# A change to a kernel

A Trainium2 kernel in raw Bass. Each change is traced through the code before it is run; then its result is given, and at the end why.

## The inputs

From the reference program:

~~~python
D_MODEL = 2048
BATCH = 1
SEQ = 256
DEPTH = 1
MIX_WIDTH = D_MODEL
GROUP_WIDTH = MIX_WIDTH // 4
HEAD_DIM = 128
N_HEADS_PER_MIXER = GROUP_WIDTH // HEAD_DIM
CHUNK = 128
SHORT_CONV = 3
CONFORMER_CONV = 31
POOL_WINDOWS = (2, 4, 8, 16)
POOL_GROUP = GROUP_WIDTH // len(POOL_WINDOWS)
D_FF = ((8 * D_MODEL // 3 + 255) // 256) * 256
PLE_DIM = 256
EPS = 1e-6
A_COLS = 2 * GROUP_WIDTH
B_COLS = 3 * GROUP_WIDTH
C_COLS = 2 * GROUP_WIDTH
D_COLS = GROUP_WIDTH
IN_COLS = A_COLS + B_COLS + C_COLS + D_COLS
N_MIXERS = 4
N_SWA = (DEPTH + 3) // N_MIXERS
N_RWKV = (DEPTH + 2) // N_MIXERS
N_MLSTM = (DEPTH + 1) // N_MIXERS
N_FOX = DEPTH // N_MIXERS
SWA_HEAD_DIM = 64
SWA_HEADS = D_MODEL // SWA_HEAD_DIM
SWA_KV_HEADS = SWA_HEADS // 8
SWA_GROUP = SWA_HEADS // SWA_KV_HEADS
SWA_WIDTH = SWA_HEADS * SWA_HEAD_DIM
SWA_KV_WIDTH = SWA_KV_HEADS * SWA_HEAD_DIM
SWA_IN = 2 * SWA_WIDTH + 2 * SWA_KV_WIDTH
SWA_WINDOW = 128
SWA_BLOCK = 128
REL_BUCKETS = 32
RWKV_N_MIX = 6
def setup_inputs(seed=0):
    out = dict(first_inputs(seed))
    for name, value in second_inputs(seed + 1).items():
        if name != "x":
            out[name + "_2"] = value
    return out
def setup_inputs(seed=0):
    import zlib
    import numpy as np
    out = dict(_drawn_inputs(seed))
    spreads = {}
    factors = {'sgu_ln_g': 5.931,
     'sgu_ln_b': 8.0,
     'sgu_b': 4.144,
     'cf_conv_b': 4.358,
     'cf_ln_g': 3.477,
     'cf_ln_b': 8.0,
     'norm_ple_g': 7.846,
     'rel_bias_2': 2.821,
     'swa_norm_2': 4.48,
     'swa_q_gain_2': 8.0,
     'swa_k_gain_2': 8.0,
     'swa_sinks_2': 32.509}
    for name, (base, spread) in spreads.items():
        noise = np.random.default_rng([zlib.crc32(name.encode()), seed]).standard_normal(out[name].shape)
        drawn = base * np.exp(spread * noise) if base else spread * noise
        out[name] = __import__('jax').numpy.asarray(drawn.astype(out[name].dtype))
    for name, factor in factors.items():
        out[name] = (out[name] * factor).astype(out[name].dtype)
    return out
~~~

## The kernel

This version passes the check below. Parts that the changes do not touch are left out, as marked.

~~~python
import numpy as np
from contextlib import ExitStack
import concourse.bass as bass
import concourse.mybir as mybir
F32 = mybir.dt.float32
F32R = mybir.dt.float32r
ALU = mybir.AluOpType
ACT = mybir.ActivationFunctionType
AX = mybir.AxisListType.X
P = 128
D = 2048
S = 256
T = S // P
CW = 512
NG = D // CW
KT = D // P
CK = 2
# ... lines 18 to 29 left out
UNITS = [(8, e) for e in "adadaaaa"]
# ... lines 31 to 45 left out
SO_UNIT = len(UNITS)
UNITS += [(8, "d")] * 4
START = [sum(n for n, _ in UNITS[:u]) for u in range(len(UNITS) + 1)]
CHUNKS = START[-1]
PROJ_UNIT, OUT_UNIT = 8, 12
WOVEN = [(0, c) for c in range(6)] + [(1, c) for c in range(6)] + [(0, 6), (0, 7), (1, 6), (1, 7)]
DOWN = WOVEN + [(d, c) for d in (2, 3) for c in range(8)]
TAIL = [(0, c) for c in range(4)] + [(1, c) for c in range(4)] + [(0, 4), (0, 5), (1, 4), (1, 5)]
TAIL += [(d, c) for d in (2, 3) for c in range(6)]
class Block:
    def __init__(self, unit, plan, **at):
        self.unit, self.plan, self.at = unit, plan, at
        self.raw, self.quads = START[unit], [p[1] for p in plan if p[0] == "g"]
        self.loads = []
        for p in plan:
            self.loads += {"n": [p], "g": [p, ("u", p[-1])]}.get(p[0], [])
    def split(self, *p):
        return self.v0 + self.plan.index(p)
    def last(self, role):
        return self.v0 + max(i for i, p in enumerate(self.plan) if p[:2] == ("n", role) or p[0] in ("gts", "u")[role])
def plain(role, *chunks):
    return [("n", role, c) for c in chunks]
def quad(kind, q):
    return [(kind, q)]
PAIR_PLAN = plain(0, 3) + quad("g", 0) + plain(0, 4) + quad("u", 0) + plain(0, 5) + quad("t", 0) + quad("s", 0)
PAIR_PLAN += plain(1, 3) + quad("g", 1) + quad("u", 1) + plain(0, 6, 7) + quad("g", 2) + quad("u", 2)
PAIR_PLAN += quad("t", 1) + quad("s", 1) + quad("t", 2) + quad("s", 2) + plain(1, 4, 5, 6, 7)
DOWN_PLANS = [plain(0, 2, 4) + plain(1, 3) + plain(0, 3) + quad("g", 0) + quad("u", 0) + quad("g", 1) + quad("t", 0)
              + quad("s", 0) + plain(1, 2) + quad("u", 1) + plain(0, 5) + quad("t", 1) + quad("s", 1)
              + plain(1, 4) + plain(0, 7, 6) + plain(1, 7, 6, 5),
              plain(0, 3, 2) + quad("g", 0) + quad("u", 0) + plain(0, 4) + quad("t", 0) + quad("g", 1) + plain(0, 5, 7)
              + quad("u", 1) + quad("s", 0) + plain(1, 5) + quad("t", 1) + quad("s", 1)
              + plain(1, 7, 4, 2) + plain(0, 6) + plain(1, 6, 3)]
PAIR_AT = {0: dict(add=1, m1=17, mix=19, gate=19, silu=20),
           1: dict(hidden=2, turn=5, m1=16, mix=20, gate=20, low=20, silu=21, put=10, fetch=13),
           2: dict(hidden=2, sums=4, turn=7, m1=19, mix=19, gate=19, low=21, silu=21, put=10, fetch=13),
           3: dict(hidden=2, turn=7, m1=15, sums_high=17, mix=20, gate=20, sums_low=21, low=21, silu=21, put=10, fetch=13)}
# ... lines 83 to 93 stand in the diff
    while s < CHUNKS:
        if s not in starts:
            order.append(("n", s, s))
            s += 1
            continue
        b = starts[s]
        b.v0 = len(order)
        for p in b.plan:
            if p[0] == "n":
                order.append(("n", s + b.loads.index(p), None))
            else:
                order.append((p[0], s + b.loads.index(("g", p[1])), s + b.loads.index(("u", p[1]))))
        s += len(b.loads)
    return order
SPLITS = split_order()
OWN = {}
LAST_READ = {}
for _v, (_kind, _a, _b) in enumerate(SPLITS):
    if _kind in "ng":
        OWN[_a] = LAST_READ[_a] = _v
    if _kind == "u":
        OWN[_b] = LAST_READ[_b] = _v
# ... lines 116 to 119 left out
QUADS = [(_a, _b) for _kind, _a, _b in SPLITS if _kind == "u"]
QUAD_BLOCKS = [b for b in BLOCKS if b.quads]
for _n, _block in enumerate(QUAD_BLOCKS):
    _block.no = _n + 1
LAST_CHUNK = {u: OWN[START[u + 1] - 1] + 1 for u in range(len(UNITS))}
# ... lines 125 to 131 stand in the diff
HALVES = "d" + "fx" + "xx" * 3 + "d" + "dx" + "aa" + "xx" + "dd" + "aa" + "xx"
H_MIX, H_X, H_VEC, H_INIT, H_PZ, H_PO, H_CB, H_CN, H_OA = 0, 1, 9, 10, 12, 14, 16, 18, 20
M_HC, M_SC, M_BG = range(3)
H_SWA = len(HALVES)
HALVES += "xx"
H_Q, H_PV = {}, {}
for _v in range(2, 9):
    if _v >= 5:
        H_PV[_v - 5, 2] = len(HALVES); HALVES += "a"
    if 4 <= _v <= 7:
        H_PV[_v - 4, 0] = len(HALVES); HALVES += "a"
    if _v <= 5:
        H_Q[_v - 2] = len(HALVES); HALVES += "aa"
    if 4 <= _v <= 7:
        H_PV[_v - 4, 1] = len(HALVES); HALVES += "a"
T_FFN, T_HID, T_PLE, T_SWA, T_K, T_OG = 0, 4, 15, 19, 22, 23
def low_count(n):
    return n + 1 - (n >= T_K)
ROUNDS = ((0, 0, 8, 1), (1, 0, 4, 2), (1, 4, 4, 2))
ATT = START[SWA_UNIT]
# ... lines 152 to 170 left out
def build(nc, x, p, norm_mix_g, w_in, sgu_ln_g, sgu_ln_b, sgu_w, sgu_b, sc_conv_w, cf_conv_w,
# ... lines 172 to 177 left out
    wpg_v, wpp_v, swi_v, swo_v = map(rows, (w_ple_gate, w_ple_proj, swa_w_in, swa_w_out))
    x_v = x.rearrange("b (t p) n -> p (b t) n", p=P)
    out_v = out.rearrange("b (t p) n -> p (b t) n", p=P)
    parked = nc.dram_tensor("parked", (P, 1024), F32, kind="Internal").ap()
    parked_m = [nc.dram_tensor(f"parked_m{i}", (P, 1024), F32, kind="Internal").ap() for i in range(3)]
    parked_p = [nc.dram_tensor(f"parked_p{i}", (P, 1024), F32, kind="Internal").ap() for i in range(4)]
    with ExitStack() as ctx:
        def sb(name, shape, dt=F32):
            return ctx.enter_context(nc.sbuf_tensor(name, shape, dt))
        def bank(name):
            return ctx.enter_context(nc.psum_tensor(name, [P, 512], F32))
        def sem(name):
            return ctx.enter_context(nc.semaphore(name))
# ... lines 191 to 200 left out
        oh, ol = sb("oh", [P, KT, S], F32R), sb("ol", [P, KT, S], F32R)
# ... lines 202 to 207 left out
        with ExitStack() as first:
            y_sums_hi, y_sums_lo = (first.enter_context(nc.sbuf_tensor(n, [P, TRIPLES, 4, P], F32R))
                                    for n in ("y_sums_hi", "y_sums_lo"))
            h_sums_hi, h_sums_lo = (first.enter_context(nc.sbuf_tensor(n, [P, PAIRS_OF_DOWN, 4, P], F32R))
                                    for n in ("h_sums_hi", "h_sums_lo"))
            h_wide = first.enter_context(nc.sbuf_tensor("h_wide", [P, PAIRS_OF_DOWN, 4, P], F32))
        tile += [sb(f"tile{i}", [P, 1024]) for i in range(4, 8)]
        big = sb("big", [P, D])
        def tok(i):
            return tile[i][:].rearrange("p (t n) -> p t n", t=T)
# ... lines 218 to 234 left out
        rr = sb("rr", [P, T])
# ... lines 236 to 245 left out
        V_CB, V_LG, V_LB, V_SC, V_PS, V_SB, V_Q, V_K = 80, 84, 88, 92, 104, 108, 112, 113
# ... lines 247 to 260 left out
        lo_ready = sem("lo_ready")
        used = sem("used")
# ... lines 263 to 294 left out
        scored = sem("scored")
# ... lines 296 to 298 left out
        og_ready = sem("og_ready")
        last_bank = sem("last_bank")
        last_sums = sem("last_sums")
        blocks_done = sem("blocks_done")
# ... lines 303 to 309 left out
        turned_lo = sem("turned_lo")
# ... lines 311 to 316 left out
        mixed_up = sem("mixed_up")
# ... lines 318 to 322 left out
        h_sums_low = sem("h_sums_low")
        mixed_added = sem("mixed_added")
# ... lines 325 to 328 left out
        def wait_unit(eng, u):
            eng.wait_ge(used, LAST_CHUNK[u])
        def wait_low(eng, v):
            s = SPLITS[v][1]
            if s in POOL_LOW:
                eng.wait_ge(low_by_pool, POOL_LOW.index(s) + 1)
            else:
                eng.wait_ge(lo_ready, v + 1 - sum(1 for i in POOL_LOW if OWN[i] < v))
# ... lines 337 to 340 left out
        def wait_half_left(eng, h):
            n = sum(1 for i in range(h + 1) if taker(i) == taker(h))
            eng.wait_ge(tp_left[taker(h)], n)
# ... lines 344 to 349 left out
        def before(h):
# ... lines 351 to 376 left out
        def turn_buffers(n):
            if n < T_PLE:
                return tile[2][:], tile[3][:]
            if n < T_K:
                i = 2 * ((n - T_PLE) % 2)
                return tile[2 + i][:], tile[3 + i][:]
            if n == T_K:
                return wide[:, 0, 1024:], wide[:, 0, 1024:]
            i = (n - T_OG) % 2
            return tile[(5, 3)[i]][:], tile[(5, 3)[i]][:]
        def bias_of(g):
            return (big, other_bias, third_bias)[g % 3][:].rearrange("p (h n) -> p h n", h=HG)
        out_t = wide[:].rearrange("p t n -> p (t n)").rearrange("p (k n) -> p k n", k=KT)
# ... lines 390 to 400 left out
        block = ctx.enter_context(nc.Block())
        @block.sync
        def _(sp_):
            def load(s, view, k, col):
                if s >= RAW:
                    wait_raw_read(sp_, s - RAW)
                sp_.dma_start(w_raw[:, s % RAW], view[:, bass.ds(k, CK), bass.ds(col, CW)]).then_inc(
                    raw_in[s % RAW], 16)
            def move(n, freed=None):
                if freed is not None:
                    sp_.wait_ge(turned, 64 * n)
                    sp_.wait_ge(turned_lo, low_count(freed))
                put(n)
                fetch(n)
            def put(n):
                sp_.wait_ge(blocks_done, n + 1)
                sp_.dma_start(parked[:, :], turn_buffers(n)[0]).then_inc(blocks_out, 16)
# ... lines 418 to 421 left out
            def fetch(n):
                sp_.wait_ge(blocks_out, 16 * (n + 1))
                from_quarters(turn_buffers(n)[1], parked, turned)
# ... lines 425 to 456 left out
            def load_block(b, of_role, row, col_of_role, n=None):
                for i, p in enumerate(b.loads):
                    role = int(p[0] == "u" or p[:2] == ("n", 1))
# ... lines 460 to 481 left out
            for n, (j, c) in enumerate(DOWN):
                load(START[PLE_UNIT] + n, wpg_v, CK * c, CW * j)
# ... lines 484 to 493 left out
            for s in range(BY_ACT[0]):
                v, c = divmod(s, 8)
                load(ATT + s, swi_v, CK * c, CW * SWA_ORDER[v])
                if s == 4:
                    move(T_SWA + 2, freed=T_SWA)
            put(T_K)
            fetch(T_K)
# ... lines 501 to 504 left out
            put(T_OG)
            fetch_probs(9)
            fetch(T_OG)
            put_probs(10)
            fetch_probs(10)
            put_probs(11)
# ... lines 511 to 526 stand in the diff
            for t in range(T):
                sp_.wait_ge(last_sums, t + 1)
                sp_.dma_start(out_v[:, t, 3 * CW:], resid[:, t, 3 * CW:]).then_inc(stored, 16)
            sp_.wait_ge(stored, 16 * (NG - 1 + T))
        @block.gpsimd
        def _(pool):
# ... lines 533 to 547 left out
            def rsqrt(k, src, n, scale):
                pool.wait_ge(want, k + 1)
                pool.tensor_scalar(eps_ms[:, k, 0:n], src, scale, EPS, ALU.mult, ALU.add).then_inc(eps_done, 1)
# ... lines 551 to 578 left out
            for g in range(4):
# ... lines 580 to 586 left out
                if g == 1:
                    pool.wait_ge(scored, 3)
# ... lines 589 to 593 left out
        def _(act):
            def load(s):
                wait_raw_read(act, s - RAW)
                v, c = divmod(s - ATT, 8)
                col = CW * SWA_ORDER[v]
                act.dma_start(w_raw[:, s % RAW], swi_v[:, CK * c:CK * (c + 1), col:col + CW]).then_inc(raw_in[s % RAW], 16)
            def split(s):
                split_high(OWN[s])
            def split_high(v):
                kind, a, b = SPLITS[v]
                s = b if kind in "ut" else a
                q = QUADS.index((a, b)) if kind != "n" else None
                if kind in "ngu":
                    act.wait_ge(raw_in[s % RAW], 16 * (s // RAW + 1))
                if kind == "t":
                    act.wait_ge(w_sums, 3 * q + 2)
                if kind == "s":
                    act.wait_ge(w_sums, 3 * q + 3)
                if v >= SPL:
                    act.wait_ge(used, v - SPL + 1)
                if kind == "u":
                    act.activation(w_hi[:, v % SPL, 1], w_raw[:, s % RAW, 1], ACT.Copy).then_inc(hi_ready, 1)
                else:
                    act.activation(w_hi[:, v % SPL], w_raw[:, s % RAW], ACT.Copy).then_inc(hi_ready, 1)
            def take(u, dst, func, scale):
                wait_unit(act, u)
                for t in range(T):
                    s_ = scale if isinstance(scale, float) else scale[:, t:t + 1]
                    last = act.activation(dst[:, t], acc[u % 2][t], func, scale=s_)
                last.then_inc(left["a"], 1)
            def high(h, dst, gains=None, halves=2):
                for i in range(halves):
# ... lines 626 to 628 left out
                    else:
                        for k in range(2):
                            last = act.activation(dst[:, 2 * i + k], half_tile(h + i)[:, k], ACT.Copy,
                                                  scale=gains[:, 2 * i + k:2 * i + k + 1])
# ... lines 633 to 653 left out
            def copy(h, dst, scale=1.0):
                for i in range(2):
                    wait_half(act, h + i)
                    act.activation(dst[:, 512 * i:512 * (i + 1)], tp[(h + i) % 2][:], ACT.Copy,
                                   scale=scale).then_inc(tp_left["a"], 1)
# ... lines 659 to 663 left out
            def conv_product(lag):
# ... lines 665 to 667 left out
                if n >= 2:
                    act.wait_ge(conv, 4 * (CONV_CHUNKS.index(BY_PRODUCT[n - 2]) + 1))
# ... lines 670 to 736 left out
            for j in range(NG):
                for c in range(8):
# ... lines 739 to 741 left out
                    if (j, c) == (0, 1):
                        wait_half_left(act, H_PO + 1)
                        for i in range(2):
                            wait_half(act, H_CN + i)
                            for k in range(2):
                                f = 2 * i + k
                                last = act.activation(feat(6)[:, f], half_tile(H_CN + i)[:, k], ACT.Silu,
                                                      bias=vec[:, V_LB + f:V_LB + f + 1],
                                                      scale=vec[:, V_LG + f:V_LG + f + 1])
# ... lines 751 to 784 left out
            def copy_m1(b):
                act.wait_ge(used, b.split("g", b.quads[-1]) + 1)
                act.activation(gates[:, 0], tp[0][:], ACT.Copy).then_inc(m1_copied, 1)
# ... lines 788 to 792 left out
            def h_sums_to_high(r):
                act.wait_ge(h_sums, 4 * r + 4)
                act.activation(h_sums_hi[:], h_wide[:], ACT.Copy).then_inc(h_sums_high, 1)
# ... lines 796 to 872 left out
            def og_high(g):
                act.wait_ge(og_ready, g + 1)
                q = slice(4 * g, 4 * g + 4)
                act.activation(oh[:, q], out_t[:, q], ACT.Copy).then_inc(turned_hi, 1)
            for v in range(9):
                for c in range(8):
# ... lines 879 to 896 left out
                    if (v, c) == (1, 3):
                        act.wait_ge(prod, 2)
                        take(SWA_UNIT, tok(0), ACT.Copy, rr)
# ... lines 900 to 905 left out
                    if c == 3 and 2 <= v <= 5:
                        if v > 2:
                            act.wait_ge(q_squares, v - 2)
                        take(SWA_UNIT + v - 1, tok(1), ACT.Copy, rr)
                    if c == 3 and v >= 6:
                        if v > 6:
                            act.wait_ge(blocks_done, T_OG + v - 6)
                        take(SWA_UNIT + v - 1, tok(1), ACT.Silu, rr)
                    if c == 3 and 5 <= v <= 8:
                        keep_output(v - 5, 1)
                    if c == 4 and 3 <= v <= 6:
                        exp(v - 3, 0)
                    if c == 4 and v >= 7:
# ... lines 919 to 937 stand in the diff
            def step(ins):
                steps[0] += 1
                ins.then_inc(vstep, 1)
                dve.wait_ge(vstep, steps[0])
            def split(s):
                if s not in POOL_LOW:
                    split_low(OWN[s])
            def split_low(v):
                kind, a, b = SPLITS[v]
                s = b if kind in "ut" else a
                dve.wait_ge(hi_ready, v + 1)
                if kind == "u":
                    dve.tensor_tensor(w_lo[:, v % SPL, 1], w_raw[:, s % RAW, 1], w_hi[:, v % SPL, 1].bitcast(F32),
                                      ALU.subtract).then_inc(lo_ready, 1)
                    dve.wait_ge(lo_ready, v + 1)
                    sum_weights(a, b)
                else:
                    dve.tensor_tensor(w_lo[:, v % SPL], w_raw[:, s % RAW], w_hi[:, v % SPL].bitcast(F32),
                                      ALU.subtract).then_inc(lo_ready, 1)
                if v and SPLITS[v - 1][0] == "u":
                    last_sum(*SPLITS[v - 1][1:])
            def sum_weights(a, b):
                q = QUADS.index((a, b))
# ... lines 961 to 965 left out
            def last_sum(a, b):
                q = QUADS.index((a, b))
# ... lines 968 to 970 left out
            def low(h, dst, hi, gains=None, halves=2):
                for i in range(halves):
                    if h + i != H_X:
                        dve.wait_ge(feat_hi, hi_count(h + i))
                    if gains is None:
# ... lines 976 to 983 left out
            def turn(n, src):
                into = turn_buffers(n)[0].rearrange("p (r k t n) -> p k t r n", r=4, k=4, t=T)
                last = dve.transpose(into, src.rearrange("p t (k r n) -> p k t r n", k=4, r=4))
                last.then_inc(blocks_done, 1)
            def turned_low(n, dst, hi, gains=None):
# ... lines 989 to 997 left out
                last.then_inc(turned_lo, 1)
# ... lines 999 to 1007 left out
            def add_resid(u, j):
                wait_unit(dve, u)
                for t in range(T):
                    cols = resid[:, t, CW * j:CW * (j + 1)]
                    last = dve.tensor_tensor(cols, acc[u % 2][t], cols, ALU.add)
                last.then_inc(left["d"], 1)
            def request(k, count):
                dve.wait_ge(squares, count)
                dve.tensor_reduce(ms[:, k, 0:T], ssq[:, {R_X: 0, R_FFN: 1, R_PLE: 2, R_FIN: 3}[k]], AX,
                                  ALU.add).then_inc(want, 1)
# ... lines 1018 to 1020 left out
            def turn_mixed(i, src):
                into = mixed[i % 2].rearrange("p (r k t n) -> p k r t n", r=4, k=4, t=T)
# ... lines 1023 to 1025 left out
            def conv_steps(lag):
                if CONV_CHUNKS[lag] in BY_PRODUCT:
# ... lines 1028 to 1031 left out
                    dve.tensor_tensor(dst, dst, lag_tile[n % 2][:, :, lag:S], ALU.add).then_inc(conv, 4)
                    return
                for f in range(4):
                    dst, (src, w_, bias) = feat(1)[:, f, lag:S], conv_operands(lag, f)
                    if lag == 0:
                        dve.tensor_scalar(dst, src, w_, bias, ALU.mult, ALU.add).then_inc(conv, 1)
                    else:
                        dve.wait_ge(conv, 4 * (lag - 1) + f + 1)
                        dve.scalar_tensor_tensor(dst, src, w_, dst, ALU.mult, ALU.add).then_inc(conv, 1)
            for u in range(8):
                for c in range(8):
# ... lines 1043 to 1045 left out
                    if s == 0:
# ... lines 1047 to 1051 left out
                        dve.wait_ge(x0_high, CK)
# ... lines 1053 to 1211 left out
            def hidden(m):
# ... lines 1213 to 1217 left out
                dve.wait_ge(mixed_up, 3 * b.no)
                dve.tensor_tensor(gates[:, 2:4], acc_pair[(b.unit + 1) % 2][:], gates[:, 2:4], ALU.add).then_inc(left["d"], 1)
# ... lines 1220 to 1230 left out
            def hidden_low(m):
                q = slice(4 * (m % 4), 4 * (m % 4) + 4)
                turned_low(T_HID + m, hl[:, q], hh[:, q])
            def mix(b):
                m5, m6, m7 = tp[1][:], sp[0][:], sp[1][:]
                dve.wait_ge(used, b.v0 + max(b.plan.index(p) for p in b.plan if p[0] == "s") + 1)
                dve.wait_ge(m1_copied, b.no)
                dve.tensor_tensor(gates[:, 2], m6, gates[:, 0], ALU.add).then_inc(mixed_up, 1)
                dve.wait_ge(mixed_up, 3 * b.no - 2)
                dve.tensor_tensor(gates[:, 1], m7, gates[:, 2], ALU.add).then_inc(mixed_up, 1)
                dve.wait_ge(mixed_up, 3 * b.no - 1)
                dve.tensor_tensor(gates[:, 2:4], m5.unsqueeze(1).to_broadcast([P, 2, CW]), gates[:, 1:3][:, ::-1],
                                  ALU.add).then_inc(mixed_up, 1)
            def sum_gate(b):
                wait_unit(dve, b.unit)
                dve.wait_ge(mixed_up, 3 * b.no)
                dve.tensor_tensor(gates[:, 0:2], acc_pair[b.unit % 2][:], gates[:, 0:2], ALU.add).then_inc(left["d"], 1)
                wait_left(dve, b.unit)
                dve.engine_nop().then_inc(gate_sum, 1)
            def columns(d):
                return resid[:, :, CW * d:CW * (d + 1)]
            def add_mixed_gate(b, d):
                dve.wait_ge(mixed_up, 3 * b.no)
                if b.at["bank"] < b.at["mixed_gate"]:
                    wait_left(dve, b.unit)
                dve.tensor_tensor(columns(d), gates[:, 0:2], columns(d), ALU.add).then_inc(mixed_added, 1)
            def add_mixed_up(b, d):
                dve.wait_ge(mixed_up, 3 * b.no)
                dve.tensor_tensor(columns(d), gates[:, 2:4], columns(d), ALU.add).then_inc(mixed_added, 1)
            def add_bank(b, d, after):
                wait_unit(dve, b.unit + d % 2)
# ... lines 1262 to 1269 stand in the diff
                dve.tensor_tensor(s3, a11, a21, ALU.subtract).then_inc(h_sums, 1)
                dve.wait_ge(h_sums, 4 * r + 1)
                dve.tensor_tensor(s2, s1, a11, ALU.subtract).then_inc(h_sums, 1)
                dve.wait_ge(h_sums, 4 * r + 3)
                dve.tensor_tensor(s4, a12, s2, ALU.subtract).then_inc(h_sums, 1)
            def h_sums_to_low(r):
                dve.wait_ge(h_sums_high, r + 1)
                dve.tensor_tensor(h_sums_lo[:], h_wide[:], h_sums_hi[:].bitcast(F32), ALU.subtract).then_inc(h_sums_low, 1)
            def sum_y(i):
# ... lines 1279 to 1282 left out
                if i == 0:
                    k = slice(0, CK * TRIPLES)
                    dve.tensor_tensor(gates[:, 0:TRIPLES].rearrange("p q (k n) -> p (q k) n", k=2), yh[:, k].bitcast(F32),
                                      yl[:, k].bitcast(F32), ALU.add).then_inc(y_sums, 1)
                if i == 1:
                    dve.tensor_tensor(a22, a21, a22, ALU.add).then_inc(y_sums, 1)
# ... lines 1289 to 1294 left out
            def first_pair():
                for c in range(16):
                    split(START[FFN_UNIT] + c)
# ... lines 1298 to 1381 left out
            def add_gated(j):
# ... lines 1383 to 1385 left out
                dve.tensor_tensor(cols, cols, tok(0), ALU.add).then_inc(x1_ready, 1)
# ... lines 1387 to 1406 left out
            def query_stats(g):
                dve.wait_ge(q_squares, g + 1)
                dve.tensor_reduce(ms[:, R_Q + g, :], tile[5][:].rearrange("p (h n) -> p h n", n=HD), AX,
                                  ALU.add).then_inc(want, 1)
            def turn_probs(g, r):
                n = 3 * g + r
                dve.wait_ge(expd, n + 1)
                if n >= 4:
                    wait_half(dve, H_PV[divmod(n - 4, 3)])
                dve.transpose(prob[n % 4][:].rearrange("p (r b n) -> p b r n", r=4, n=32),
                              tile[(2, 6)[n % 2]][:].rearrange("p (b r n) -> p b r n", r=4, n=32)).then_inc(p_blocks, 1)
            def softmax_max(g, r):
# ... lines 1419 to 1434 left out
                last.then_inc(scored, 1)
                dve.wait_ge(scored, n + 1)
# ... lines 1437 to 1440 left out
                dve.tensor_tensor(ssink[:, n, 0:nh], sinks[:, of_group], negm[:, n, 0:nh], ALU.add).then_inc(smax, 1)
# ... lines 1442 to 1448 left out
            def scale_gate(g):
                wait_left(dve, SWA_UNIT + 5 + g)
                by = rden[:, 3 * g:3 * g + 2].unsqueeze(3).to_broadcast([P, T, HG, HD])
                gate_ = tile[1][:].rearrange("p (t h n) -> p t h n", t=T, h=HG)
                dve.tensor_tensor(gate_, gate_, by, ALU.mult).then_inc(gate_scaled, 1)
            def turn_gate(g):
                dve.wait_ge(gate_scaled, g + 1)
                turn(T_OG + g, tok(1))
            def gated(g):
                wait_half_left(dve, H_PV[g, 2])
                dve.wait_ge(turned, 64 * (T_OG + g + 1))
                gate_ = turned_tile(T_OG + g)
                cols = out_t[:, 4 * g:4 * g + 4].rearrange("p k (t q n) -> p k t q n", t=T, q=4)
                for t in range(T):
                    last = dve.tensor_tensor(cols[:, :, t], cols[:, :, t], gate_[:, :, t], ALU.mult)
                last.then_inc(og_ready, 1)
            def og_low(g):
                dve.wait_ge(turned_hi, T_OG + g + 1)
                q = slice(4 * g, 4 * g + 4)
                dve.tensor_tensor(ol[:, q], out_t[:, q], oh[:, q].bitcast(F32), ALU.subtract).then_inc(turned_lo, 1)
            for v in range(9):
                for c in range(8):
# ... lines 1471 to 1488 left out
                    if (v, c) == (1, 2):
                        dve.wait_ge(got, R_SWA + 1)
                        dve.tensor_tensor(rr[:], rs[:, R_FIN, 0:T], rs[:, R_SWA, 0:T], ALU.mult).then_inc(prod, 1)
                    if (v, c) == (2, 0):
# ... lines 1493 to 1495 left out
                        for t in range(T):
                            last = dve.tensor_reduce(ms[:, R_K, 4 * t:4 * t + 4],
                                                     tok(5)[:, t, 0:256].rearrange("p (h n) -> p h n", n=HD), AX, ALU.add)
# ... lines 1499 to 1508 left out
                    if (v, c) == (2, 2):
                        turn(T_K, tok(2))
# ... lines 1511 to 1517 left out
                    if c == 3 and v >= 6:
                        scale_gate(v - 6)
                    if c == 3 and v >= 7:
                        gated(v - 7)
                    if c == 4 and 4 <= v <= 7:
                        turn_probs(v - 4, 2)
                        denominators(v - 4, 2)
                    if c == 4 and v >= 7:
                        og_low(v - 7)
                    if c == 5 and 3 <= v <= 6:
# ... lines 1528 to 1553 stand in the diff
                dve.tensor_tensor(cols, acc[(SO_UNIT + 3) % 2][t], cols, ALU.add).then_inc(last_sums, 1)
        @block.tensor
        def _(pe):
            def chunk(s, u, c, xh, xl, by_bank=None):
                if c == 0 and u >= 2:
                    wait_left(pe, u - 2)
                v = OWN[s]
                wait_low(pe, v)
                n = UNITS[u][0]
                for t in range(T):
                    for k in range(CK):
                        f = CK * c + k
                        dst, tk = acc[u % 2][t], slice(P * t, P * (t + 1))
                        pe.matmul(dst, xh[:, f, tk], w_lo[:, v % SPL, k], start=(f == 0), stop=False)
                        pe.matmul(dst, xh[:, f, tk], w_hi[:, v % SPL, k], start=False, stop=False)
                        last = pe.matmul(dst, xl[:, f, tk], w_hi[:, v % SPL, k], start=False,
                                         stop=(f == CK * n - 1))
                    if by_bank is not None:
                        last.then_inc(by_bank, 1)
                if by_bank is None:
                    last.then_inc(used, 1)
            def free(h):
                if before(h) is not None:
                    wait_half_left(pe, before(h))
# ... lines 1578 to 1610 left out
            def first_chunk(c):
# ... lines 1612 to 1632 left out
                pe.wait_ge(lo_ready, c + 1)
                products(yh, w_lo, False, False)
                wait_half_left(pe, H_X + c)
                products(yl, w_hi, False, True).then_inc(used, 1)
# ... lines 1637 to 1690 left out
            for j in range(NG):
                for c in range(8):
# ... lines 1693 to 1700 left out
                    chunk(START[u] + c, u, c, hh, hl)
                    if (j, c) == (0, 1):
                        pe.wait_ge(oa_ready, 1)
                        to_features(H_OA, tok(5))
            def first_pair():
                for c in range(16):
                    i, k = WOVEN[c]
# ... lines 1708 to 1714 stand in the diff
                            "g": [m1, gate_[0]], "u": [up[0]], "t": [m7, m6], "s": [m5, gate_[1]]}
                left_over = {}
                for p in b.plan:
                    for bank_ in products["n%d" % p[1] if p[0] == "n" else p[0]]:
                        left_over[id(bank_)] = left_over.get(id(bank_), 0) + 1
                begun = set()
                def product(bank_, x_, v, k):
                    left_over[id(bank_)] -= 1
                    pe.matmul(bank_, x_[0], w_lo[:, v % SPL, k], start=id(bank_) not in begun, stop=False)
                    begun.add(id(bank_))
                    pe.matmul(bank_, x_[0], w_hi[:, v % SPL, k], start=False, stop=False)
                    return pe.matmul(bank_, x_[1], w_hi[:, v % SPL, k], start=False, stop=left_over[id(bank_)] == 0)
                def tokens(q, k, t):
                    f, tk = CK * q + k, slice(P * t, P * (t + 1))
                    return xh[:, f, tk], xl[:, f, tk]
                def sums(q, f):
                    return sums_hi[:, q, f], sums_lo[:, q, f]
                firsts = [min(i for i, p in enumerate(b.plan) if p[:2] == ("n", role) or p[0] in ("gts", "u")[role])
                          for role in range(2)]
                first_quad = min(i for i, p in enumerate(b.plan) if p[0] == "g")
                for i, p in enumerate(b.plan):
                    v = b.v0 + i
                    kind, q = p[0], p[-1]
                    before(i, p)
                    for role in range(2):
                        if i == firsts[role]:
                            wait_left(pe, b.unit + role - 2)
                    if i == first_quad and b.no > 1:
                        pe.wait_ge(mixed_up, 3 * (b.no - 1))
                    wait_low(pe, v)
                    if kind == "n":
# ... lines 1746 to 1751 stand in the diff
                    if kind == "u":
                        last = product(up[0], sums(q, 2), v, 1)
                    if kind == "t":
                        product(m7, sums(q, 1), v, 0)
                        last = product(m6, sums(q, 0), v, 1)
# ... lines 1757 to 1763 stand in the diff
                        pe.wait_ge(y_sums_low, 1)
                block(PAIR[m], yh, yl, y_sums_hi, y_sums_lo, before)
            def down(r, e):
                b = DOWNS[r][e]
                late = min(i for i, p in enumerate(b.plan) if p[0] == "n" and p[-1] >= 6)
                def before(i, p):
                    if e == 0 and i == 0:
                        pe.wait_ge(turned_lo, T_HID + 4 * r + 3)
                    if e == 0 and i == late:
                        pe.wait_ge(turned_lo, T_HID + 4 * r + 4)
                    if e == 0 and p == ("g", 0):
                        pe.wait_ge(h_sums_low, r + 1)
                block(b, hh, hl, h_sums_hi, h_sums_lo, before)
# ... lines 1777 to 1784 left out
            for n, (d, c) in enumerate(TAIL):
                if n == 0:
                    pe.wait_ge(turned_lo, T_HID + PAIRS - 1)
                if n == 8:
                    pe.wait_ge(turned_lo, T_HID + PAIRS)
                chunk(START[DOWN_UNIT[2]] + n, DOWN_UNIT[2] + d, c, hh, hl)
            for n, (j, c) in enumerate(DOWN):
                if j == 0 and c in (0, 2, 4, 6):
                    pe.wait_ge(turned_lo, T_PLE + c // 2 + 1)
                chunk(START[PLE_UNIT] + n, PLE_UNIT + j, c, yh, yl)
            def score(g, r):
                n = 3 * g + r
                t, h0, nh, nk = ROUNDS[r]
                if n:
                    pe.wait_ge(scored, n)
# ... lines 1800 to 1824 left out
            for v in range(9):
                for c in range(8):
                    u = SWA_UNIT + v
                    if v == 0 and c in (0, 2, 4):
                        pe.wait_ge(turned_lo, T_SWA + c // 2 + 1)
                    if (v, c) == (0, 6):
                        wait_half_left(pe, H_SWA + 1)
                    chunk(START[u] + c, u, c, hh, hl)
                    if (v, c) == (0, 2):
                        pe.wait_ge(x1_ready, 4)
                        to_features(H_SWA, resid[:, :, 3 * CW:])
# ... lines 1836 to 1842 left out
                        score(v - 3, 2)
                    if c == 4 and 2 <= v <= 5:
                        wait_left(pe, u - 1)
                        to_features(H_Q[v - 2], tok(1))
                    if c == 6 and 2 <= v <= 5:
# ... lines 1848 to 1857 stand in the diff
        "swa_w_in_2", "swa_q_gain_2", "swa_k_gain_2", "swa_sinks_2", "swa_w_out_2"]
def kernel(**inputs):
    import numpy as _np
    import concourse.bacc as _bacc
    from concourse import mybir as _mybir
# ... lines 1863 to 1877 left out
~~~

## The check

Each version is built for the chip and then run in the instruction-level simulator with its race detector on. The run must end, and the outputs must be finite and agree with the reference within bounds. A version can fail by a data race, a semaphore race, a deadlock, NaN or inf, wrong values, a read of memory that it has not written, or a refusal by the build. The simulator fills memory that was never written with NaN and refuses most reads of bytes that still belong to an earlier tile. The race detector takes semaphore waits and drains, with what follows from them, as order. Queue order serves between TensorE's matmuls and transposes, except in the row-tile case below; on another engine it does not order a compute instruction's write after an earlier compute instruction's read, whatever the distance. It also counts as data races, when nothing orders them, two engines on one PSUM bank and 32-partition quadrant, reads included; two matmuls from different row tiles of one tiling mode into one bank and quadrant; and two Pool instructions in which different Q7 cores both read or both write the same 16 partitions, the cores being counted from each operand's start partition. A wait on an engine's compute instruction covers its earlier compute instructions. Most reads of SBUF or PSUM bytes last written under another tensor's name are refused, padding included.

## Change 1, to the kernel above

~~~diff
--- before.py
+++ after.py
@@ -83,11 +83,19 @@
 DOWN_AT = [dict(hidden=1, turn=3, low=13, m1=14, mix=15, mixed_gate=16, bank=18, mixed_up=19, put=9, fetch=11),
            dict(add=1, m1=11, mix=16, mixed_up=17, mixed_gate=19, bank=19)]
 TRIPLES, PAIRS_OF_DOWN = 3, 2
+SO_PLANS = [plain(0, 2, 3) + plain(1, 2, 3) + quad("g", 0) + quad("u", 0) + plain(0, 4) + quad("t", 0) + plain(0, 5)
+            + quad("s", 0) + quad("g", 1) + quad("u", 1) + plain(1, 4) + quad("t", 1) + quad("s", 1)
+            + plain(1, 5) + plain(0, 6, 7) + plain(1, 6, 7),
+            plain(0, 3, 2) + quad("g", 0) + quad("u", 0) + plain(0, 4) + quad("t", 0) + quad("g", 1) + plain(0, 5, 7)
+            + quad("u", 1) + quad("s", 0) + plain(0, 6) + quad("t", 1) + quad("s", 1) + plain(1, 2, 3, 4, 5, 6, 7)]
+SO_AT = [dict(scale=2, turn=4, gated=12, low=13, m1=13, mix=16, mixed_gate=17, mixed_up=18, bank=19, put=10, fetch=10),
+         dict(add=1, m1=11, mix=14, mixed_gate=15, mixed_up=16, bank=17)]
 PAIR = {}
 for _m in range(1, PAIRS):
     PAIR[_m] = Block(PAIR_UNIT[_m], PAIR_PLAN, **(PAIR_AT[1] if _m > 7 and _m % 4 else PAIR_AT[_m % 4]))
 DOWNS = [[Block(DOWN_UNIT[_r] + 2 * _e, DOWN_PLANS[_e], **DOWN_AT[_e]) for _e in range(2)] for _r in range(2)]
-BLOCKS = sorted(list(PAIR.values()) + DOWNS[0] + DOWNS[1], key=lambda b: b.raw)
+OUT_PAIRS = [Block(SO_UNIT + 2 * _e, SO_PLANS[_e], **SO_AT[_e]) for _e in range(2)]
+BLOCKS = sorted(list(PAIR.values()) + DOWNS[0] + DOWNS[1] + OUT_PAIRS, key=lambda b: b.raw)
 def split_order():
     order, s = [], 0
     starts = {b.raw: b for b in BLOCKS}
@@ -125,7 +133,6 @@
 LAST_CHUNK[FFN_UNIT] = OWN[START[FFN_UNIT] + 13] + 1
 LAST_CHUNK[DOWN_UNIT[2]] = OWN[START[DOWN_UNIT[2]] + 9] + 1
 LAST_CHUNK[PLE_UNIT] = OWN[START[PLE_UNIT] + 13] + 1
-LAST_CHUNK[SO_UNIT] = OWN[START[SO_UNIT] + 13] + 1
 for _block in BLOCKS:
     for _role in range(2):
         LAST_CHUNK[_block.unit + _role] = _block.last(_role) + 1
@@ -511,16 +518,18 @@
             put(T_OG + 1)
             fetch_probs(11)
             fetch(T_OG + 1)
-            for n, (d, c) in enumerate(DOWN):
-                load(START[SO_UNIT] + n, swo_v, CK * c, CW * d)
-                if n == 5:
-                    put(T_OG + 2)
-                if n == 6:
-                    fetch(T_OG + 2)
-                if n == 12:
-                    put(T_OG + 3)
-                if n == 13:
-                    fetch(T_OG + 3)
+            for e, b in enumerate(OUT_PAIRS):
+                for i, p in enumerate(b.loads):
+                    role = int(p[0] == "u" or p[:2] == ("n", 1))
+                    load(b.raw + i, swo_v, CK * p[-1], CW * (2 * e + role))
+                    if e == 0 and i == 5:
+                        put(T_OG + 2)
+                    if e == 0 and i == 6:
+                        fetch(T_OG + 2)
+                    if i == b.at.get("put"):
+                        put(T_OG + 3)
+                    if i == b.at.get("fetch"):
+                        fetch(T_OG + 3)
             for j in range(NG - 1):
                 wait_left(sp_, SO_UNIT + j)
                 sp_.dma_start(out_v[:, :, CW * j:CW * (j + 1)], resid[:, :, CW * j:CW * (j + 1)]).then_inc(stored, 16)
@@ -919,19 +928,24 @@
                         og_high(v - 7)
                     if c == 6 and 5 <= v <= 8:
                         keep_output(v - 5, 2)
+                    if (v, c) == (8, 5):
+                        h_sums_to_high(2)
                     if c == 6 and 4 <= v <= 7:
                         keep_output(v - 4, 0)
                     if c == 7 and 3 <= v <= 6:
                         exp(v - 3, 1)
-            for n in range(len(DOWN)):
-                split(START[SO_UNIT] + n)
-                if n == 3:
-                    act.wait_ge(blocks_done, T_OG + 3)
-                    take(SO_UNIT - 1, tok(1), ACT.Silu, rr)
-                if n == 4:
-                    og_high(2)
-                if n == 10:
-                    og_high(3)
+            for e, b in enumerate(OUT_PAIRS):
+                for i in range(len(b.plan)):
+                    split_high(b.v0 + i)
+                    if i == b.at.get("scale"):
+                        act.wait_ge(blocks_done, T_OG + 3)
+                        take(SO_UNIT - 1, tok(1), ACT.Silu, rr)
+                    if e == 0 and i == 4:
+                        og_high(2)
+                    if i == b.at.get("low"):
+                        og_high(3)
+                    if i == b.at["m1"]:
+                        copy_m1(b)
         @block.vector
         def _(dve):
             steps = [0]
@@ -1262,8 +1276,13 @@
                 dve.wait_ge(mixed_added, after)
                 dve.tensor_tensor(columns(d), acc_pair[(b.unit + d) % 2][:], columns(d), ALU.add).then_inc(left["d"], 1)
             def sum_h(r):
-                a_ = turn_buffers(T_HID + 4 * r)[1].rearrange("p (q c k t n) -> p c k t q n", q=4, c=2, k=2, t=T)
-                into = h_wide[:].rearrange("p c (k t) (q n) -> p c k t q n", k=2, q=4)
+                if r < 2:
+                    a_ = turn_buffers(T_HID + 4 * r)[1].rearrange("p (q c k t n) -> p c k t q n", q=4, c=2, k=2, t=T)
+                    into = h_wide[:].rearrange("p c (k t) (q n) -> p c k t q n", k=2, q=4)
+                else:
+                    a_ = out_t[:, 0:4].rearrange("p (c k) (t n) -> p c k t n", c=2, t=T)
+                    into = h_wide[:].rearrange("p c (k t) n -> p c k t n", k=2)
+                    dve.wait_ge(og_ready, 1)
                 a11, a12, a21, a22 = a_[:, :, 0, 0], a_[:, :, 1, 0], a_[:, :, 0, 1], a_[:, :, 1, 1]
                 s2, s4, s3, s1 = into[:, :, 0, 0], into[:, :, 1, 0], into[:, :, 0, 1], into[:, :, 1, 1]
                 dve.tensor_tensor(s1, a21, a22, ALU.add).then_inc(h_sums, 1)
@@ -1528,26 +1547,40 @@
                         softmax_max(v - 3, 1)
                     if c == 5 and v >= 6:
                         turn_gate(v - 6)
+                    if (v, c) == (8, 2):
+                        sum_h(2)
+                    if (v, c) == (8, 7):
+                        h_sums_to_low(2)
                     if c == 6 and 3 <= v <= 6:
                         turn_probs(v - 3, 0)
                         denominators(v - 3, 0)
                     if c == 7 and 2 <= v <= 5:
                         query_stats(v - 2)
-            for n in range(len(DOWN)):
-                split(START[SO_UNIT] + n)
-                if n == 3:
-                    scale_gate(3)
-                    gated(2)
-                if n == 4:
-                    turn_gate(3)
-                    og_low(2)
-                if n == 9:
-                    gated(3)
-                if n == 10:
-                    og_low(3)
-                if n in (17, 19, 27):
-                    d = (17, 19, 27).index(n)
-                    add_resid(SO_UNIT + d, d)
+            for e, b in enumerate(OUT_PAIRS):
+                n = 8 + 2 * e
+                for i in range(len(b.plan)):
+                    split_low(b.v0 + i)
+                    if i == b.at.get("scale"):
+                        scale_gate(3)
+                        gated(2)
+                    if i == b.at.get("turn"):
+                        turn_gate(3)
+                        og_low(2)
+                    if i == b.at.get("gated"):
+                        gated(3)
+                    if i == b.at.get("low"):
+                        og_low(3)
+                    if i == b.at.get("add"):
+                        add_bank(OUT_PAIRS[0], 1, n)
+                    if i == b.at["mix"]:
+                        mix(b)
+                    if i == b.at["mixed_gate"]:
+                        add_mixed_gate(b, 2 * e)
+                    if i == b.at["mixed_up"]:
+                        add_mixed_up(b, 2 * e + 1)
+                    if i == b.at["bank"]:
+                        add_bank(b, 2 * e, n + 1)
+            dve.wait_ge(mixed_added, 12)
             for t in range(T):
                 dve.wait_ge(last_bank, t + 1)
                 cols = resid[:, t, 3 * CW:]
@@ -1708,7 +1741,7 @@
                     if c in (0, 2, 4, 12):
                         pe.wait_ge(turned_lo, T_FFN + k // 2 + 1)
                     chunk(START[FFN_UNIT] + c, FFN_UNIT + i, k, yh, yl)
-            def block(b, xh, xl, sums_hi, sums_lo, before):
+            def block(b, xh, xl, sums_hi, sums_lo, before, by_bank=None):
                 gate_, up = acc[b.unit % 2], acc[(b.unit + 1) % 2]
                 m1, m5, m6, m7 = tp[0][:], tp[1][:], sp[0][:], sp[1][:]
                 products = {"n0": [gate_[0], gate_[1]] * CK, "n1": [up[0], up[1]] * CK,
@@ -1746,6 +1779,8 @@
                         for t in range(T):
                             for k in range(CK):
                                 last = product((gate_, up)[p[1]][t], tokens(q, k, t), v, k)
+                            if by_bank is not None and i == len(b.plan) - 1:
+                                last.then_inc(by_bank, 1)
                     if kind == "g":
                         product(m1, tokens(q, 0, 0), v, 0)
                         last = product(gate_[0], tokens(q, 1, 0), v, 1)
@@ -1757,7 +1792,8 @@
                     if kind == "s":
                         product(m5, sums(q, 3), v, 0)
                         last = product(gate_[1], tokens(q, 1, 1), v, 1)
-                    last.then_inc(used, 1)
+                    if by_bank is None or i < len(b.plan) - 1:
+                        last.then_inc(used, 1)
             def pair(m):
                 def before(i, p):
                     if m == 1 and p == ("g", 0):
@@ -1848,10 +1884,19 @@
                         score(v - 2, 0)
                     if c == 6 and 4 <= v <= 7:
                         weigh(v - 4, 1)
-            for n, (d, c) in enumerate(DOWN):
-                if d == 0 and c in (0, 2, 4, 6):
-                    pe.wait_ge(turned_lo, low_count(T_OG + c // 2))
-                chunk(START[SO_UNIT] + n, SO_UNIT + d, c, oh, ol, by_bank=last_bank if n == len(DOWN) - 1 else None)
+            def before_out(i, p):
+                if i == 0:
+                    pe.wait_ge(turned_lo, low_count(T_OG + 1))
+                if p == ("n", 0, 4):
+                    pe.wait_ge(turned_lo, low_count(T_OG + 2))
+                if p == ("n", 0, 6):
+                    pe.wait_ge(turned_lo, low_count(T_OG + 3))
+                if p == ("g", 0):
+                    wait_half_left(pe, H_PV[3, 2])
+                    pe.wait_ge(scored, 12)
+                    pe.wait_ge(h_sums_low, 3)
+            for e, b in enumerate(OUT_PAIRS):
+                block(b, oh, ol, h_sums_hi, h_sums_lo, (before_out, lambda i, p: None)[e], last_bank if e else None)
 _INS = ["x", "p", "norm_mix_g", "w_in", "sgu_ln_g", "sgu_ln_b", "sgu_w", "sgu_b", "sc_conv_w", "cf_conv_w",
         "cf_conv_b", "cf_ln_g", "cf_ln_b", "pool_w", "pool_scale", "w_out", "norm_ffn_g", "w_gate", "w_up",
         "w_down", "norm_ple_g", "w_ple_gate", "w_ple_proj", "final_norm_g", "rel_bias_2", "swa_norm_2",
~~~

### Trace

1. The hunks, in order.
 - `SO_PLANS`, `SO_AT`, `OUT_PAIRS`: the output projection's four units become two `Block`s of 20 splits and 16 loads each, appended to `BLOCKS`. This changes `SPLITS`, `OWN`, `QUADS` and `QUAD_BLOCKS`.
 - `LAST_CHUNK[SO_UNIT]`: the override is removed. The loop over `BLOCKS` now sets it.
 - Sync: `swo_v` loads follow `b.loads`, and the put/fetch of `T_OG + 2` and `T_OG + 3` move with them.
 - ScalarE: `h_sums_to_high(2)` at (8, 5), `split_high` per plan entry, `copy_m1`.
 - VectorE `sum_h`: a branch for r = 2 reads `out_t[:, 0:4]`.
 - VectorE loops: `sum_h(2)`, `h_sums_to_low(2)`, direct `split_low` calls, `mix`, the adds, and a wait on `mixed_added` 12.
 - TensorE: `by_bank` in `block`, and `before_out` with the two block calls.

2. The plans by hand.
 - Plan 0: n0-2, n0-3, n1-2, n1-3, g0, u0, n0-4, t0, n0-5, s0, g1, u1, n1-4, t1, s1, n1-5, n0-6, n0-7, n1-6, n1-7. That is 20 entries.
 - Its loads are 12 plain plus 2 for each of two quads, 16 in all, which is two units of 8.
 - Plan 1: n0-3, n0-2, g0, u0, n0-4, t0, g1, n0-5, n0-7, u1, s0, n0-6, t1, s1, n1-2 to n1-7. Also 20 and 16.
 - Both roles cover chunks 2 to 7 plainly and 0, 1 by quads. No chunk is missing.

3. Are the quad sums taken over the right features? Quad q uses f = 2q + k, so quads 0 and 1 use features 0 to 3. `out_t[:, 0:4]` split as `(c k) (t n)` gives that. The views have shape [P, 2, 128] on both sides, and s1 to s4 fill all of `h_wide`. `og_ready` ≥ 1 comes from `gated(0)` at (7, 3), before (8, 2). This closes.

4. Counters.
 - Each of four DOWN blocks adds 2 to `mixed_added`, giving 8. With e = 0, n = 8, `add_bank(b, 0, 9)` follows the gate add.
 - With e = 1, n = 10: unit 1's bank waits 10, column 2 waits 11, and the final wait is 12. Four increments are added, so 12 is reached.
 - `mixed_up` and `m1_copied` use `b.no`, which continues over the two new blocks.
 - The last chunk increments `last_bank` per t and not `used`. Nothing shown needs that last `used`: the tail uses `last_bank`.

5. Does the gate path stall?
 - `scale_gate(3)` and `gated(2)` run at entry 2, `turn_gate(3)` at 4, `gated(3)` at 12, `og_low(3)` at 13.
 - `put(T_OG + 3)` stands after load 10, which is n1-4, entry 12. VectorE splits entry 12 before `gated(3)`, so that load is not behind it.
 - ScalarE's `og_high(3)` at 13 follows `split_high(13)`. TensorE needs group 2 at n0-4 (low at entry 4) and group 3 at n0-6, entry 16 (low at 13).
 - Load 6 stands before the fetch of `T_OG + 2` and waits for load 6 − RAW to be read. RAW is left out, and any RAW of at least 4 is enough. No cycle shown here.

6. Memory of the sums. `h_sums_hi`, `h_sums_lo` and `h_wide` were allocated inside `with ExitStack() as first`, closed before `tile4` to `tile7` and `big`.
 - The y sums take 2 × 6144 = 12288 bytes and the h tensors 3 × 4096 = 12288, together 24576. The later tensors take 4 × 4096 + 8192 = 24576.
 - If space is handed back in that order, `h_sums_hi` lies on `tile7`, `h_sums_lo` on the first half of `big`, `h_wide` on its second half.
 - `big` is `bias_of(3)`, last used in group 3's softmax. `dve.wait_ge(scored, n + 1)` follows that, before (8, 2). The write to `h_wide` on VectorE is ordered by it.
 - Who uses `tile7` late in v = 8 is left out (the `prob` list and `weigh`). ScalarE writes it at (8, 5) after waiting `h_sums` 12 and the weight splits. A race there is possible but not shown.

7. PSUM. The g product writes `tp[0]`, and later entries `tp[1]` and `sp`. `before_out` at g0 waits for half `H_PV[3, 2]` left and `scored` 12. The Trainium skill's PSUM page requires ordering by bank and quadrant, and these waits give it for the first block. For the second, `pe.wait_ge(mixed_up, 3 * (b.no - 1))` covers the mix reads. Closes.

8. The weight splits and their semaphores. The old loop called `split(START[SO_UNIT] + n)`, which respects `POOL_LOW`. The new one calls `split_low(b.v0 + i)`, whose "u" arm holds:
 `dve.wait_ge(lo_ready, v + 1)`
 - Can `lo_ready` reach v + 1 here? The printed increments of `lo_ready` are one per `split_low`. Splits of chunks in `POOL_LOW` are skipped by `if s not in POOL_LOW: split_low(OWN[s])`.
 - `wait_low` states the same count: `lo_ready` is awaited at `v + 1 - sum(1 for i in POOL_LOW if OWN[i] < v)`, while Pool's chunks count on `low_by_pool`.
 - So after k Pool chunks, VectorE's own split v leaves `lo_ready` at v + 1 − k. The "u" wait asks for v + 1 and has no such correction.

9. Where do the `POOL_LOW` chunks lie? The definition is left out. The earlier version passes, and its last quad is in `PAIR[10]`. Its "u" waits need `lo_ready` = v + 1 there, with VectorE as the only shown producer. Therefore no `POOL_LOW` chunk precedes the last "u" split of `PAIR[10]`. If the list is not empty, its chunks lie in the tail, PLE, SWA or SO units. The count correction and separate semaphore `low_by_pool` suggest it is not empty.

10. Following it with k Pool chunks before SO.
 - VectorE passes entries 0 to 4 of the first block; those have only `hi_ready` waits.
 - At entry 5, u0, v = v0 + 5, it writes `w_lo[:, v % SPL, 1]`, bringing `lo_ready` to v0 + 6 − k, then waits for v0 + 6.
 - Later increments all come from VectorE itself, which is standing in that wait. No other engine is shown to raise `lo_ready`.
 - ScalarE then stops at entry 7, t0, whose `w_sums` 3q + 2 comes from the `sum_weights` behind the wait. TensorE stops for splits after u0. Sync cannot send the last results. The run does not end.
 - If the Pool chunks lie inside SO after u0, VectorE would split them a second time, over Pool's own split, which is no better. Only an empty list escapes.

11. Weighing. Plans, sums, accumulation and `mixed_added` close on the printed lines. The `tile7` overlap is possible but its deciding lines are left out; it would be met earlier, at (8, 5). The strongest finding is the uncorrected `dve.wait_ge(lo_ready, v + 1)`, reached for the first time after chunks split by Pool. With a non-empty `POOL_LOW` before SO it stops VectorE on every schedule. The forecast is a hang at u0 of the first output block.

Verdict before the run: it deadlocks (chance of passing: 22 in 100).

### Result

The version deadlocked.

~~~text
DeadlockException: Deadlock detected!
simulate(): machine quiescent with 52 timeline(s) still parked — deadlock:
  core 0 I-1238: parked on SemWait { wait: SyncWait { sync_type: semaphore, id: 125, ant_name: Some("lo_ready"), wait_mode: sem_ge_imm, wait_value: Some(542), wait_reg: None }, receive_overhead_ns: 0 }
  core 0 I-13030: parked on SemWait { wait: SyncWait { sync_type: semaphore, id: 125, ant_name: Some("lo_ready"), wait_mode: sem_ge_imm, wait_value: Some(539), wait_reg: None }, receive_overhead_ns: 29 }
~~~

## Trying a fix

Steps 8 to 10 found this. I-1238's 542 is likely VectorE's uncorrected u0 wait: v = 541, v0 = 536. I-13030's 539 then fits TensorE at entry 6, 536 + 7 − 4, so likely k = 4. The wait needs `wait_low`'s count; the new plans stay.

~~~diff
--- before.py
+++ after.py
@@ -964,5 +964,5 @@
                     dve.tensor_tensor(w_lo[:, v % SPL, 1], w_raw[:, s % RAW, 1], w_hi[:, v % SPL, 1].bitcast(F32),
                                       ALU.subtract).then_inc(lo_ready, 1)
-                    dve.wait_ge(lo_ready, v + 1)
+                    wait_low(dve, v)
                     sum_weights(a, b)
                 else:
~~~

`wait_low(dve, v)` asks for exactly the count that VectorE's own "u" split brings, and equals v + 1 in the earlier blocks. It still covers that split before `sum_weights`. The early `lo_ready` wait of `first_chunk` needs no change. What remains is what the hang hid: the reuse of `gates`. Passing is somewhat more likely than not. Chance of passing: 66 in 100.

The patched version passed the check.

The run confirms the patch, not run on a chip; it cures the fault and gives up nothing of the change. The try's "v = 541, v0 = 536" and "k = 4" are false: counted from the shapes, since part of `UNITS` is left out, 468 chunks and 38 quads precede the block, so v0 = 544 and VectorE's wait at u0 asks for 550; 539, read as TensorE's wait at entry 6, gives k = 12. The 542 likely belongs to Sync's wait before reloading the raw slot of g0 (553 + 1 − 12); `wait_raw_read` is left out.

## Why change 1 failed

The rule comes from the code: a wait on a cumulative semaphore may count only increments that are made. `split` skips the chunks in `POOL_LOW`, and those count on `low_by_pool`.

The same line stood in the passing kernel. There the last "u" split lay in `PAIR[10]`; since that version passed, no Pool chunk can have come before it. `OUT_PAIRS` puts "u" splits after some Pool chunks.

A chip would hang too (not run): the Trainium skill's page on debugging hangs lists unsatisfiable semaphore waits as a cause.

The trace in hindsight. Step 8 decided it: the "u" wait "has no such correction", while `wait_low` has one. Step 10 placed the stop correctly; by the recount its v0 + 6 − k and v0 + 6 are 538 and 550. Its remark that entries 0 to 4 have only `hi_ready` waits holds for the splits alone: VectorE also passes the waits of `scale_gate(3)` and `gated(2)` at entry 2 and of `turn_gate(3)` and `og_low(2)` at entry 4. Step 9 inferred where the Pool chunks lie, since `POOL_LOW` is left out; the result and the repair settle that some precede u0, likely twelve. Step 5's bound on RAW, step 10's `w_sums` claim and step 6's doubt about `tile7` also rested on left-out lines. The patched version leaves the `tile7` placement as it was and passes, so the doubt closes for the simulator.

To carry over. When work that waits on a cumulative semaphore is moved or repeated later in a kernel, recount each wait value against the increments that are really made by then, leaving out those that are skipped, as here where another engine takes a share of the work.
